# A change to a kernel

A Trainium2 kernel in raw Bass for eight cores. Each change is traced through the code before it is run; then its result is given, and at the end why.

## The inputs

From the reference program:

~~~python
D_MODEL = 2048
BATCH = 4
SEQ = 2048
DEPTH = 1
D_MIX = D_MODEL
HEAD_DIM = 64
D_ATTN = D_MIX // 2
N_Q_HEADS = D_ATTN // HEAD_DIM
N_KV_HEADS = 2
Q_PER_KV = N_Q_HEADS // N_KV_HEADS
D_KV = N_KV_HEADS * HEAD_DIM
WINDOW = 128
BLOCK = WINDOW
D_SGU = D_MIX - D_ATTN
SGU_GROUPS = 8
SGU_GROUP_DIM = D_SGU // SGU_GROUPS
CHUNK = 128
D_IN = D_ATTN + 2 * D_KV + D_ATTN + 3 * D_SGU
EPS = 1e-6
def setup_inputs(seed: int = 0) -> dict:
    key = jax.random.key(seed)
    ks = jax.random.split(key, 14)
    f32 = jnp.float32
    x = jax.random.normal(ks[0], (BATCH, SEQ, D_MODEL), f32)
    c = jax.random.normal(ks[1], (BATCH, D_MODEL), f32)
    norm_g = 1.0 + 0.05 * jax.random.normal(ks[2], (DEPTH, D_MODEL), f32)
    w_ada = 0.5 * D_MODEL ** -0.5 * jax.random.normal(ks[3], (DEPTH, D_MODEL, 3 * D_MODEL), f32)
    b_ada = 0.02 * jax.random.normal(ks[4], (DEPTH, 3 * D_MODEL), f32)
    w_in = D_MODEL ** -0.5 * jax.random.normal(ks[5], (DEPTH, D_MODEL, D_IN), f32)
    attn_sinks = 0.5 * jax.random.normal(ks[6], (DEPTH, N_Q_HEADS), f32)
    sgu_ln_g = 1.0 + 0.05 * jax.random.normal(ks[7], (DEPTH, D_SGU), f32)
    sgu_ln_b = 0.02 * jax.random.normal(ks[8], (DEPTH, D_SGU), f32)
    sgu_w = CHUNK ** -0.5 * jax.random.normal(ks[9], (DEPTH, SGU_GROUPS, CHUNK, CHUNK), f32)
    sgu_b = 1.0 + 0.1 * jax.random.normal(ks[10], (DEPTH, SGU_GROUPS, CHUNK), f32)
    w_out = D_MIX ** -0.5 * jax.random.normal(ks[11], (DEPTH, D_MIX, D_MODEL), f32)
    final_g = 1.0 + 0.05 * jax.random.normal(ks[12], (D_MODEL,), f32)
    return {"x": x, "c": c, "norm_g": norm_g, "w_ada": w_ada, "b_ada": b_ada,
            "w_in": w_in, "attn_sinks": attn_sinks, "sgu_ln_g": sgu_ln_g,
            "sgu_ln_b": sgu_ln_b, "sgu_w": sgu_w, "sgu_b": sgu_b, "w_out": w_out,
            "final_g": final_g}
~~~

## The kernel

This version passes the check below. Parts that the changes do not touch are left out, as marked.

~~~python
import numpy as np
import concourse.bass as bass
import concourse.mybir as mybir
from concourse.bass_utils import run_bass_kernel_spmd
F32 = mybir.dt.float32
BF16 = mybir.dt.bfloat16
U32 = mybir.dt.uint32
ALU = mybir.AluOpType
AF = mybir.ActivationFunctionType
AX = mybir.AxisListType
D = 2048
T = 1024
TH = T + 128
NB = 8
D_IN = 5376
EPS = 1e-6
NCORES = 8
NEG = -1e30
Q0, U0, K0, V0, V1, GA0, VS0, GS0, OUT0 = 0, 8, 16, 17, 18, 19, 27, 35, 43
NU = 32
SC0, SH0, CO0, GT0 = 0, 4, 8, 13
SHM, COM, GTM = 4, 5, 6
SHIFT_AT = {9: 4, 12: 5, 16: 6}
GATE_AT = {23: 0, 28: 1, 30: 2, 33: 3}
OUTS = [(b, h) for h in range(2) for b in range(3)] + [(b, h) for b in range(3, 8) for h in range(2)]
FIN = [max(j for j, o in enumerate(OUTS) if o[0] == b) for b in range(8)]
MIX_AT = {42: 0, 43: 1, 44: 2, 47: 3, 49: 4, 51: 5, 53: 6, 55: 7}
PARTS = [(j, g) for j in range(2) for g in (0, 2, 1, 3)] + [(j, g) for j in range(2) for g in range(4, 8)]
PARTS += [(2, g) for g in (0, 2, 1, 3, 4, 5, 6, 7)] + [(3, g) for g in (2, 3, 0, 4, 5, 1, 6, 7)]
SUMS = [(j, g) for j, g in PARTS if g >= 2]
def alike(i):
    return sum((SUMS[k][0] == 0) == (SUMS[i][0] == 0) for k in range(i))
def unit(i):
    half, r = i // 16, i % 16
    return r // 4, 4 * half + r % 4
STEP_POS = [(int(20.5 + 0.7 * k), int((20.5 + 0.7 * k) % 1 * 16)) for k in range(10)]
# ... lines 37 to 39 left out
def steps(g, ends):
    return [k for k, (sg, kc) in enumerate(STEP_POS) if sg == g and (kc == 15) == ends]
def pr(g):
    return g % 2
def done(g):
    return g + 1 if g < 2 else g - 5
def build_nc():
    nc = bass.Bass("TRN2", target_bir_lowering=False)
    def din(name, shape):
        return nc.dram_tensor(name, list(shape), F32, kind="ExternalInput").ap()
# ... lines 50 to 63 left out
    y_d = nc.dram_tensor("y", [T, D], F32, kind="ExternalOutput").ap()
    def shaped(ap, dims):
        if len(dims) == 1:
            return ap
        names = "abcd"[:len(dims)]
        sizes = dict(zip(names, dims))
        return ap.rearrange("p (%s) -> p %s" % (" ".join(names), " ".join(names)), **sizes)
    def own(name, dims, dtype, parts=128):
        n = int(np.prod(dims))
        return shaped(nc.alloc_sbuf_tensor("sb_" + name, [parts, n], dtype)[:, :], dims)
    def arena(name, nbytes):
        return nc.alloc_sbuf_tensor(name, [128, nbytes // 4], F32)
    def part(ar, off, dims, dtype):
        n = int(np.prod(dims)) * (2 if dtype == BF16 else 4)
        base = ar[:, off // 4:(off + n) // 4]
        if dtype == BF16:
            base = base.bitcast(BF16)
        return shaped(base, dims)
    aT_a = arena("aT", 32768)
    aT = part(aT_a, 0, [16, T], BF16)
    xs = [part(aT_a, 8192 * i, [D], F32) for i in range(3)]
    xn = [part(aT_a, 24576 + 4096 * i, [D], BF16) for i in range(2)]
    hT_a = arena("hTa", 36864)
    hT = part(hT_a, 0, [16, TH], BF16)
    fg_bc = part(hT_a, 0, [D], F32)
    xd = [part(hT_a, 8192 + 8192 * i, [D], F32) for i in range(3)]
    tmp = [part(hT_a, 32768 + 2048 * i, [512], F32) for i in range(2)]
    qT_a = arena("qT", 16384)
    qT = part(qT_a, 0, [8, T], BF16)
    Wnat = part(qT_a, 0, [8, 128], F32)
    Wtmp = part(qT_a, 4096, [8, 128], F32)
    vn_a = arena("vn", 16384)
    vn = part(vn_a, 0, [8, 1024], BF16)
    sq = part(vn_a, 0, [D], BF16)
    bl = part(vn_a, 4096, [1024], F32)
    br = part(vn_a, 8192, [1024], F32)
    ring_a = arena("ring", 65536)
    ring = [part(ring_a, s * 16384, [16, 512], BF16) for s in range(4)]
    gate_a = arena("gatea", 8192)
    gate_bc = part(gate_a, 0, [D], F32)
    ring += [part(aT_a, 0, [16, 512], BF16), part(vn_a, 0, [16, 512], BF16), part(gate_a, 0, [16, 256], BF16)]
    acc = [part(aT_a, 16384 + 4096 * i, [T], F32) for i in range(4)] + [part(gate_a, 4096 * i, [T], F32) for i in range(2)]
    kdup = own("kdup", [2, TH], BF16)
    V = own("V", [9, 128], BF16)
    R = own("R", [8, 128], F32)
    WT = own("WT", [8, 128], BF16)
    P = own("P", [3, 4, 132], BF16)
    PTc = own("PTc", [2, 4, 128], BF16)
    PTp = own("PTp", [2, 4, 128], BF16)
    mrow_a = arena("mrow", 4096)
    modrow = part(mrow_a, 0, [2, 512], F32)
    tnh_a = arena("tnha", 4096)
    tnh = part(tnh_a, 0, [1024], F32)
    mixb = [part(mrow_a, 0, [1024], F32), tnh]
    ident = own("ident", [128], BF16)
    identf = own("identf", [128], F32)
    selmat = own("selmat", [128], F32)
    sel = own("sel", [5], F32)
    onec = own("onec", [1], F32)
    mcur = own("mcur", [128], F32)
    mjc = own("mjc", [128], BF16)
    mjp = own("mjp", [128], BF16)
    neg0 = own("neg0", [256], BF16)
    cact_a = arena("cacta", 1152)
    cact = part(cact_a, 0, [16, 36], BF16)
    sqo = part(cact_a, 0, [512], BF16)
    shc = own("shc", [16, 36], BF16)
    qb = own("qb", [8], F32)
    ub = own("ub", [8], F32)
    kb = own("kb", [2], F32)
    c16 = part(hT_a, 0, [128], F32)[0:16]
    b48 = part(hT_a, 512, [128], F32)[0:48]
    ng16 = part(hT_a, 1024, [128], F32)[0:16]
    lg8 = part(hT_a, 1536, [128], F32)[0:8]
    cst = own("cst", [88], F32)
    cT, badaT, ngT, lgT = cst[:, 0:16], cst[:, 16:64], cst[:, 64:80], cst[:, 80:88]
    tT = own("tT", [16], F32)
    cs = own("cs", [16], BF16)
    modT = own("modT", [32], F32)
    geff = own("geff", [16], F32)
    ssq = own("ssq", [16], F32)
    rtmp = own("rtmp", [16], F32)
    rstd = own("rstd", [16], F32)
    fss = own("fss", [8, 4], F32)
    fsum = own("fsum", [8], F32)
    frt = own("frt", [8], F32)
    frs = own("frs", [8], F32)
    mhalf = own("mhalf", [1], F32)
    lnst = own("lnst", [8, 16], F32)
    sinkb = own("sinkb", [16], F32)
    hp = own("hp", [1], F32)
    nmax = own("nmax", [3, 4], F32)
    den = own("den", [3, 4], F32)
    rden = own("rden", [3, 4], F32)
    pp = [nc.alloc_psum_tensor("pp%d" % i, [128, 1024], F32) for i in range(4)]
    def pair(i):
        return pp[i][:, :]
    def pair_bf(i):
        return pp[i][:, :].bitcast(BF16).rearrange("p (c t) -> p c t", t=128)
    def bank(i, a=0, b=512, p=(0, 128)):
        return pp[i // 2][p[0]:p[1], (i % 2) * 512 + a:(i % 2) * 512 + b]
    SC = pp[2][:, :].rearrange("p (h k) -> p h k", h=4)
    PT = bank(6).bitcast(BF16)[:, 0:512].rearrange("p (h q) -> p h q", h=4)
    PV = bank(7, 0, 256)
    def sl(i, n=128):
        return slice(i * n, i * n + n)
    def sem(name):
        return nc.alloc_semaphore(name)
    d_c, d_cst, d_w, d_hp, d_gb, d_fg = sem("d_c"), sem("d_cst"), sem("d_w"), sem("d_hp"), sem("d_gb"), sem("d_fg")
    d_x = [sem("d_x%d" % i) for i in range(3)]
    d_ring = [sem("d_ring%d" % i) for i in range(7)]
    d_xd = [sem("d_xd%d" % i) for i in range(3)]
    d_od = [sem("d_od%d" % i) for i in range(3)]
    pe_su, pe_xt, pe_ada, pe_mt, pe_g = sem("pe_setup"), sem("pe_xt"), sem("pe_ada"), sem("pe_modt"), sem("pe_group")
    pe_S, pe_T, pe_PV, pe_mix, pe_sel, pe_o = sem("pe_scores"), sem("pe_ptrans"), sem("pe_pv"), sem("pe_mix"), sem("pe_gatesel"), sem("pe_out")
    act_gr, act_h = sem("act_gaterow"), sem("act_h")
    act_su, act_sq, act_ev, act_mr, act_t = sem("act_setup"), sem("act_sq"), sem("act_hT"), sem("act_modrow"), sem("act_tanh")
    act_q, act_u, act_hs, act_k, act_e, act_fs = sem("act_q"), sem("act_u"), sem("act_shift"), sem("act_k"), sem("act_exp"), sem("act_fsq")
    dve_su, dve_xn, dve_ev, dve_mod, dve_h = sem("dve_setup"), sem("dve_xn"), sem("dve_hT"), sem("dve_mod"), sem("dve_h")
    dve_q, dve_k, dve_v, dve_ga, dve_gs, dve_u = sem("dve_q"), sem("dve_k"), sem("dve_v"), sem("dve_ga"), sem("dve_gs"), sem("dve_u")
    dve_hs, dve_cb, dve_us = sem("dve_shift"), sem("dve_corr"), sem("dve_ugate")
    pe_sp, act_sp, dve_sp = sem("pe_part"), sem("act_part"), sem("dve_part")
    dve_bs, dve_ag, dve_ln, pool_gt, dve_mx = sem("dve_bnstats"), sem("dve_bnaggr"), sem("dve_ln"), sem("pool_gate"), sem("dve_mixadd")
    dve_cp, dve_max, dve_rd, act_n, dve_pt, dve_at = sem("dve_sel"), sem("dve_max"), sem("dve_rden"), sem("act_norm"), sem("dve_pt"), sem("dve_attn")
    dve_m, dve_a, dve_fr, dve_o = sem("dve_outmul"), sem("dve_resid"), sem("dve_fsum"), sem("dve_y")
    pool_su, pool_rt, pool_rs, pool_e, pool_ln = sem("pool_setup"), sem("pool_rtmp"), sem("pool_rstd"), sem("pool_eps"), sem("pool_lnrstd")
    pool_mix, pool_ml, pool_a, pool_ft, pool_fr = sem("pool_mix"), sem("pool_mixlast"), sem("pool_resid"), sem("pool_ftmp"), sem("pool_frstd")
    def wcol(dram, c0, n=512):
        return dram[:, c0:c0 + n].rearrange("(k p) n -> p k n", p=128)
    XD = ((act_sq, 9), (dve_xn, 9))
    tiles = [("sc0", 1, ()), ("q0", 0, ()), ("sc1", 3, ()), ("q1", 2, ()),
             ("sc2", 1, ((pe_ada, 1),)), ("sc3", 5, ((act_sq, 9), (pe_su, 4))), ("u0", 4, XD),
             ("sh0", 1, ((pe_ada, 3),)), ("u1", 3, ((pe_ada, 2),)), ("sh1", 5, ((pe_ada, 4),)),
             ("kv", 6, ((dve_sp, 36),)), ("sh2", 1, ((pe_ada, 5),)), ("sh3", 5, ((pe_ada, 6),)),
             ("ga0", 1, ((pe_ada, 7),)), ("ga1", 5, ((pe_ada, 8),)), ("g0", 0, ((pe_ada, 9),)),
             ("vs0", 3, ((pe_ada, 12),)), ("vs1", 2, ((pe_ada, 10),)), ("g1", 1, ((pe_g, done(GA0 + 3)),)),
             ("g2", 0, ((pe_ada, 14),)), ("gs0", 1, ((pe_ada, 15),)), ("g3", 0, ((pe_ada, 16),)),
             ("gs1", 0, ((pe_ada, 17),)), ("w0", 3, ((pe_g, done(GS0 - 1)),)), ("w1", 2, ((pe_g, done(GS0 - 1)),)),
             ("w2", 1, ((pe_g, done(GS0 + 3)),)), ("w3", 0, ((pe_g, done(OUT0 - 1)),))]
    tile_at = {}
    uses = [0] * 7
    for name, slot, free in tiles:
        uses[slot] += 1
        tile_at[name] = (slot, 16 * uses[slot], free)
    src_of = {}
    for j in range(4):
        src_of["sh%d" % j] = wcol(wada_d, 512 * j)
        src_of["sc%d" % j] = wcol(wada_d, 2048 + 512 * j)
        src_of["g%d" % j] = wcol(wada_d, 4096 + 512 * j)
        src_of["w%d" % j] = wcol(wout_d, 512 * j)
    for j in range(2):
        src_of["q%d" % j] = wcol(win_d, 512 * j)
        src_of["ga%d" % j] = wcol(win_d, 1280 + 512 * j)
        src_of["u%d" % j] = wcol(win_d, 2304 + 512 * j)
        src_of["vs%d" % j] = wcol(win_d, 3328 + 512 * j)
        src_of["gs%d" % j] = wcol(win_d, 4352 + 512 * j)
    src_of["kv"] = wcol(win_d, 1024, 256)
    def emptied(e, g):
        if g < U0:
            e.wait_ge(act_q if g == 0 else dve_q, 1)
# ... lines 224 to 241 left out
    def shifted(e, c):
        if c % 3 == 2:
            e.wait_ge(act_hs, c // 3 + 1)
        else:
            e.wait_ge(dve_hs, c + 1 - (c + 1) // 3)
    with nc.Block() as block:
# ... lines 248 to 283 left out
        def _(e):
            def load(name):
                slot, _, free = tile_at[name]
                for s, v in free:
                    e.wait_ge(s, v)
                e.dma_start(out=ring[slot], in_=src_of[name]).then_inc(d_ring[slot], 16)
# ... lines 290 to 313 left out
            for b in range(9):
                e.wait_ge(act_sq, b + 1)
                e.tensor_scalar(out=rtmp[:, b:b + 1], in0=ssq[:, b:b + 1], scalar1=1.0 / D, scalar2=EPS,
                                op0=ALU.mult, op1=ALU.add).then_inc(pool_rt, 1)
                e.wait_ge(pool_rt, b + 1)
                e.tensor_tensor(out=rstd[:, b:b + 1], in0=rtmp[:, b:b + 1], in1=mhalf, op=ALU.pow).then_inc(pool_rs, 1)
# ... lines 320 to 323 left out
            def gate(t):
                e.wait_ge(act_gr, t + 1)
                e.wait_ge(d_gb, 16)
                o = gate_bc[:, sl(t, 512)]
                e.tensor_tensor(out=o, in0=o, in1=modrow[:, t % 2], op=ALU.add).then_inc(pool_gt, 1)
# ... lines 329 to 332 left out
            for b in range(NB):
                e.wait_ge(dve_ag, b + 1)
                e.tensor_scalar(out=lnst[:, b, 14:15], in0=lnst[:, b, 13:14], scalar1=1.0, scalar2=EPS,
                                op0=ALU.mult, op1=ALU.add).then_inc(pool_e, 1)
                e.wait_ge(pool_e, b + 1)
                e.tensor_tensor(out=lnst[:, b, 15:16], in0=lnst[:, b, 14:15], in1=mhalf, op=ALU.pow).then_inc(pool_ln, 1)
# ... lines 339 to 349 left out
            def mix(b):
                e.wait_ge(dve_mx, b + 1)
                m = mixb[b % 2].rearrange("p (a b) -> p a b", a=8)
                n = 7 if b == 0 else 8
                e.wait_ge(dve_us, n)
                e.tensor_tensor(out=aT[:, 8:8 + n, sl(b)], in0=m[:, 0:n], in1=aT[:, 8:8 + n, sl(b)],
                                op=ALU.mult).then_inc(pool_mix, 1)
                if b == 0:
                    e.wait_ge(dve_us, 8)
                    e.tensor_tensor(out=aT[:, 15, sl(b)], in0=m[:, 7], in1=aT[:, 15, sl(b)],
                                    op=ALU.mult).then_inc(pool_ml, 1)
            def norm(b):
                e.wait_ge(dve_fr, b + 1)
                e.tensor_scalar(out=frt[:, b:b + 1], in0=fsum[:, b:b + 1], scalar1=1.0 / D, scalar2=EPS,
                                op0=ALU.mult, op1=ALU.add).then_inc(pool_ft, 1)
                e.wait_ge(pool_ft, b + 1)
                e.tensor_tensor(out=frs[:, b:b + 1], in0=frt[:, b:b + 1], in1=mhalf, op=ALU.pow).then_inc(pool_fr, 1)
# ... lines 367 to 382 left out
        def _(e):
            def copy(out, in_, scale=1.0):
                return e.activation(out=out, in_=in_, func=AF.Copy, scale=scale)
# ... lines 386 to 393 left out
            def square(b):
                e.wait_ge(d_x[b % 3], 16 * (b // 3 + 1))
                if b >= 1:
                    e.wait_ge(act_sq, b)
                e.activation(out=sq, in_=xs[b % 3], func=AF.Square, accum_out=ssq[:, b:b + 1]).then_inc(act_sq, 1)
            def mod_row(m, rows, src):
                e.wait_ge(pe_ada, rows)
                if m >= 2:
                    e.wait_ge(*((pe_mt, m - 1) if m < GTM + 2 else (pool_gt, m - GTM - 1)))
                copy(modrow[:, m % 2], src).then_inc(act_mr, 1)
            def scale(j):
                e.wait_ge(dve_mod, 2 * j + 2)
                if j == 0:
                    e.wait_ge(dve_ev, 9)
                    e.wait_ge(act_ev, 9)
                c = 4 * j + 3
                copy(hT[:, c], hT[:, c], geff[:, c:c + 1]).then_inc(act_h, 1)
            def add_shift(c):
                e.wait_ge(dve_mod, 9)
                e.wait_ge(pe_g, done(V1))
                e.activation(out=hT[:, c], in_=hT[:, c], func=AF.Identity, bias=modT[:, c:c + 1]).then_inc(act_hs, 1)
            def first_part(g):
                for h in range(2):
                    e.wait_ge(pe_sp, 2 * SUMS.index((0, g)) + h + 1)
                    copy(acc[g - 2][:, sl(h, 512)], bank(4 + h), 0.125).then_inc(act_sp, 1)
            square(0)
            for b in range(9):
                if b < 8:
                    square(b + 1)
                e.wait_ge(pe_xt, b + 1)
                copy(hT[:, 0:8, sl(b)], pair_bf(b % 2)[:, 0:8, :]).then_inc(act_ev, 1)
                if b == 6:
                    e.wait_ge(pool_su, 16)
                    copy(WT, Wtmp, 0.5).then_inc(act_su, 1)
                if b == 7:
                    mod_row(0, SC0 + 1, bank(6))
            scale(0)
            e.wait_ge(pe_su, 4)
            copy(R.rearrange("p a b -> p (a b)"), pair(2), 0.5).then_inc(act_su, 1)
            first_part(2)
            first_part(3)
            mod_row(1, SC0 + 2, bank(6))
            scale(1)
            for g in range(4, 8):
                first_part(g)
            for j in range(2, 4):
                mod_row(j, SC0 + j + 1, bank(6))
                scale(j)
            e.wait_ge(pe_g, done(0))
            copy(qT[:, 0], pair(0), 0.125).then_inc(act_q, 1)
            for g in range(U0, GA0):
                if g % 2 == 0 and g < K0:
                    e.wait_ge(pe_g, done(g))
                    copy(aT[:, g], pair(pr(g))).then_inc(act_u, 1)
                if g == K0:
                    e.wait_ge(pe_g, done(K0))
                    for half in range(2):
                        copy(kdup[64 * half:64 * half + 64, 0, 128:TH], pp[pr(K0)][0:64, :]).then_inc(act_k, 1)
                if g == V0:
                    e.wait_ge(pe_g, done(V0))
                    for half in range(2):
                        copy(kdup[64 * half:64 * half + 64, 0, 0:128], bank(2 * pr(V0), 0, 128, p=(0, 64))).then_inc(act_k, 1)
            mod_row(SHM, SH0 + 4, bank(6))
            for c in range(2, 16, 3):
                add_shift(c)
            mod_row(COM, CO0 + 5, bank(4))
            def exps(i):
                if 1 <= i <= NU:
                    e.wait_ge(dve_rd, i)
                    for k in range(4):
                        e.activation(out=P[:, (i - 1) % 3, k, 0:128], in_=P[:, (i - 1) % 3, k, 0:128], func=AF.Copy,
                                     scale=rden[:, (i - 1) % 3, k:k + 1]).then_inc(act_n, 1)
                if i >= NU:
                    return
                e.wait_ge(dve_max, i + 1)
                if i >= 3:
                    e.wait_ge(pe_T, i - 2)
                    e.wait_ge(dve_rd, i - 2)
                for k in range(4):
                    e.activation(out=P[:, i % 3, k, 0:129], in_=SC[:, k, 0:129], func=AF.Exp,
                                 bias=nmax[:, i % 3, k:k + 1], accum_out=den[:, i % 3, k:k + 1]).then_inc(act_e, 1)
            tan = 0
            for g in range(GA0, OUT0):
                for k in steps(g, False):
                    if g not in GATE_AT or STEP_POS[k][1] <= 9:
                        exps(k)
                if g in GATE_AT:
                    t = GATE_AT[g]
                    mod_row(GTM + t, GT0 + t + 1, bank(2 * (1 - pr(g))))
                    e.wait_ge(pe_sel, t + 1)
                    copy(modrow[:, t % 2], bank(2 * (1 - pr(g)) + 1), 0.5).then_inc(act_gr, 1)
                    for k in steps(g, False):
                        if STEP_POS[k][1] > 9:
                            exps(k)
                if g < VS0 or g >= GS0:
                    e.wait_ge(pe_g, done(g))
                    e.wait_ge(dve_ga, min(tan, 8))
                    if tan >= 9:
                        e.wait_ge(dve_us, tan - 8)
                    e.activation(out=tnh, in_=pair(pr(g)), func=AF.Tanh, scale=0.5).then_inc(act_t, 1)
                    tan += 1
                for k in steps(g, True):
                    exps(k)
            for j, (b, h) in enumerate(OUTS):
                for k in steps(OUT0 + j, True):
                    exps(k)
                for i in range(2):
                    n, bt = 2 * j + i, 2 * h + i
                    if n == 31:
                        e.wait_ge(dve_a, 1)
                    else:
                        e.wait_ge(pool_a, n + 1)
                    if n >= 1:
                        e.wait_ge(act_fs, n)
                    e.activation(out=sqo, in_=xd[b % 3][:, sl(bt, 512)], func=AF.Square,
                                 accum_out=fss[:, b, bt:bt + 1]).then_inc(act_fs, 1)
        @block.vector
        def _(e):
            def tt(out, in0, in1, op):
                return e.tensor_tensor(out=out, in0=in0, in1=in1, op=op)
            def cp(out, in_):
                return e.tensor_copy(out=out, in_=in_)
            def ts(out, in0, s1, s2, op0, op1):
                return e.tensor_scalar(out=out, in0=in0, scalar1=s1, scalar2=s2, op0=op0, op1=op1)
            def stt(out, in0, s, in1, op0, op1):
                return e.scalar_tensor_tensor(out=out, in0=in0, scalar=s, in1=in1, op0=op0, op1=op1)
# ... lines 520 to 526 left out
            e.tensor_reduce(out=sel, in_=identf.rearrange("p (r j) -> p j r", r=4)[:, 0:5, :], axis=AX.X, op=ALU.add)
            cp(ident, identf).then_inc(dve_su, 1)
            e.wait_ge(act_su, 1)
            stt(cs, tT, 1.0, cT, ALU.add, ALU.mult).then_inc(dve_su, 1)
            e.wait_ge(dve_su, 4)
            cp(cact[:, :, 4], cs).then_inc(dve_su, 1)
            def normal(b):
                e.wait_ge(pool_rs, b + 1)
                if b >= 2:
                    e.wait_ge(pe_xt, b - 1)
                ts(xn[b % 2], xs[b % 3], rstd[:, b:b + 1], None, ALU.mult, ALU.bypass).then_inc(dve_xn, 1)
            normal(0)
            for b in range(9):
# ... lines 540 to 550 left out
            e.wait_ge(d_hp, 32)
            ts(neg0[:, 0:128], hp[:, 0:1].broadcast_to([128, 128]), -1.0, -NEG, ALU.add, ALU.mult).then_inc(dve_su, 1)
            def scale(j):
                c0 = 16 + 4 * j
                e.wait_ge(pe_mt, j + 1)
                stt(modT[:, c0:c0 + 4], bank(7, c0, c0 + 4), 0.5, badaT[:, c0:c0 + 4], ALU.mult, ALU.add).then_inc(dve_mod, 1)
                e.wait_ge(dve_mod, 2 * j + 1)
                stt(geff[:, 4 * j:4 * j + 4], modT[:, c0:c0 + 4], 1.0, ngT[:, 4 * j:4 * j + 4],
                    ALU.add, ALU.mult).then_inc(dve_mod, 1)
                e.wait_ge(dve_mod, 2 * j + 2)
                e.wait_ge(act_ev, 9)
                e.wait_ge(dve_ev, 9)
                for c in range(4 * j, 4 * j + 3):
                    ts(hT[:, c], hT[:, c], geff[:, c:c + 1], None, ALU.mult, ALU.bypass).then_inc(dve_h, 1)
            def add_part(j, g):
                last = SUMS.index((j - 1, g))
                for h in range(2):
                    e.wait_ge(pe_sp, 2 * SUMS.index((j, g)) + h + 1)
                    e.wait_ge(act_sp if j == 1 else dve_sp, 2 * alike(last) + h + 1)
                    a = acc[g - 2][:, sl(h, 512)]
                    stt(qT[:, g, sl(h, 512)] if j == 3 else a, bank(4 + h), 0.125, a, ALU.mult,
                        ALU.add).then_inc(dve_sp, 1)
            scale(0)
            scale(1)
            for j in range(1, 4):
# ... lines 576 to 579 left out
                if j == 3:
                    e.wait_ge(pe_g, done(1))
                    ts(qT[:, 1], pair(1), 0.125, None, ALU.mult, ALU.bypass).then_inc(dve_q, 1)
            for g in range(U0, GA0):
                if g % 2 == 1 and g < K0:
# ... lines 585 to 590 left out
                if g == V0:
                    e.wait_ge(pe_g, done(V0))
                    for half in range(2):
                        cp(kdup[64 * half:64 * half + 64, 1, 0:128], bank(2 * pr(V0), 0, 128, p=(64, 128))).then_inc(dve_k, 1)
                    ts(V[:, 0:4].rearrange("p a b -> p (a b)"), bank(2 * pr(V0) + 1), 0.5, None, ALU.mult,
                       ALU.bypass).then_inc(dve_v, 1)
                    e.wait_ge(act_k, 4)
                    ts(V[:, 8], bank(2 * pr(V0), 128, 256), 0.5, None, ALU.mult, ALU.bypass).then_inc(dve_v, 1)
                if g == V1:
                    e.wait_ge(pe_g, done(V1))
                    ts(V[:, 4:8].rearrange("p a b -> p (a b)"), bank(2 * pr(V1)), 0.5, None, ALU.mult,
                       ALU.bypass).then_inc(dve_v, 1)
            e.wait_ge(pe_mt, SHM + 1)
            stt(modT[:, 0:16].rearrange("p (j m) -> p j m", j=4), bank(7, 0, 16).rearrange("p (m j) -> p j m", j=4), 0.5,
                badaT[:, 0:16].rearrange("p (j m) -> p j m", j=4), ALU.mult, ALU.add).then_inc(dve_mod, 1)
            e.wait_ge(dve_mod, 9)
            cp(shc[:, :, 4], modT[:, 0:16]).then_inc(dve_mod, 1)
            e.wait_ge(pe_g, done(V1))
            for c in range(16):
                if c % 3 != 2:
                    ts(hT[:, c], hT[:, c], modT[:, c:c + 1], None, ALU.add, ALU.bypass).then_inc(dve_hs, 1)
            e.wait_ge(pe_mt, COM + 1)
            terms = bank(7, 32, 52).rearrange("p (m j) -> p j m", j=5)
            ts(qb.rearrange("p (j m) -> p j m", j=2), terms[:, 1:3], 0.125, None, ALU.mult, ALU.bypass).then_inc(dve_cb, 1)
            cp(kb, bank(7, 56, 58)).then_inc(dve_cb, 1)
            cp(ub.rearrange("p (j m) -> p j m", j=2), terms[:, 3:5]).then_inc(dve_cb, 1)
            e.wait_ge(dve_cb, 2)
            e.wait_ge(act_q, 1)
            e.wait_ge(act_k, 4)
            e.wait_ge(dve_k, 4)
            e.wait_ge(dve_sp, 36)
            e.wait_ge(dve_q, 1)
            for g in range(2):
                ts(kdup[:, g], kdup[:, g], kb[:, g:g + 1], None, ALU.add, ALU.bypass).then_inc(dve_cb, 1)
            for c in range(8):
                ts(qT[:, c], qT[:, c], qb[:, c:c + 1], None, ALU.add, ALU.bypass).then_inc(dve_cb, 1)
            e.wait_ge(dve_v, 3)
            stt(V, bank(6, 0, 128).unsqueeze(1).broadcast_to([128, 9, 128]), 0.5, V, ALU.mult, ALU.add).then_inc(dve_cb, 1)
            mcur_b = mcur.bitcast(U32).unsqueeze(1).broadcast_to([128, 4, 128])
            mjc_b = mjc.unsqueeze(1).broadcast_to([128, 4, 128])
            mjp_b = mjp.unsqueeze(1).broadcast_to([128, 4, 128])
            def select_max(i):
                ghp, n = unit(i)
                e.wait_ge(pe_S, i + 1)
                e.copy_predicated(out=SC[:, :, 0:128], mask=mcur_b, data=SC[:, :, 128:256]).then_inc(dve_cp, 1)
                e.wait_ge(dve_cp, 2 * i + 1)
                s4 = 4 * ghp
                cp(SC[:, :, 128:129].rearrange("p (a b) o -> p a b o", a=2),
                   sinkb[:, s4:s4 + 4].rearrange("p (b a) -> p a b", a=2).unsqueeze(3)).then_inc(dve_cp, 1)
                e.wait_ge(dve_cp, 2 * i + 2)
                if i >= 3:
                    e.wait_ge(act_e, 4 * (i - 2))
                e.tensor_reduce(out=nmax[:, i % 3], in_=SC[:, :, 0:129], axis=AX.X, op=ALU.max,
                                negate=True).then_inc(dve_max, 1)
            def invert(i):
                e.wait_ge(act_e, 4 * i + 4)
                if i >= 3:
                    e.wait_ge(act_n, 4 * (i - 2))
                e.reciprocal(out=rden[:, i % 3], in_=den[:, i % 3]).then_inc(dve_rd, 1)
            def split(i):
                e.wait_ge(pe_T, i + 1)
                if i >= 2:
                    e.wait_ge(pe_PV, i - 1)
                tt(PTc[:, i % 2], PT, mjc_b, ALU.mult).then_inc(dve_pt, 1)
                tt(PTp[:, i % 2], PT, mjp_b, ALU.mult).then_inc(dve_pt, 1)
            def gated(i):
                ghp, n = unit(i)
                e.wait_ge(pe_PV, i + 1)
                e.wait_ge(dve_ga, 2 * ghp + 2)
                o = aT[:, 2 * ghp:2 * ghp + 2, sl(n)]
                tt(o, PV.rearrange("p (c q) -> p c q", c=2), o, ALU.mult).then_inc(dve_at, 1)
            def attend(s):
                if 0 <= s - 1 < NU:
                    invert(s - 1)
                if s < NU:
                    select_max(s)
                if 0 <= s - 3:
                    gated(s - 3)
                if 0 <= s - 2 < NU:
                    split(s - 2)
            def mix_add(g):
                b = MIX_AT[g]
                e.wait_ge(pe_mix, b + 1)
                if b == 1:
                    e.wait_ge(dve_us, 8)
                if b >= 2:
                    e.wait_ge(pool_mix, b - 1)
                    e.wait_ge(pool_ml, 1)
                p = 1 - pr(g)
                for c in range(8):
                    m = stt(mixb[b % 2][:, sl(c)], pp[p][:, sl(c)], lgT[:, c:c + 1], R[:, c], ALU.mult, ALU.add)
                m.then_inc(dve_mx, 1)
            tan = 0
            for g in range(GA0, OUT0):
                for k in steps(g, False):
                    if g not in MIX_AT or STEP_POS[k][1] <= 4:
                        attend(k)
                if g in MIX_AT:
                    mix_add(g)
                    for k in steps(g, False):
                        if STEP_POS[k][1] > 4:
                            attend(k)
                if g < VS0:
                    c = g - GA0
                    tan += 1
                    e.wait_ge(act_t, tan)
                    stt(aT[:, c], tnh, 1.0, pair(pr(g)), ALU.add, ALU.mult).then_inc(dve_ga, 1)
                elif g < GS0:
                    b = g - VS0
                    e.wait_ge(pe_g, done(g))
# ... lines 701 to 704 left out
                    e.wait_ge(pool_ln, b + 1)
                    ts(vn[:, b], pair(pr(g)), lnst[:, b, 12:13], lnst[:, b, 15:16], ALU.subtract, ALU.mult).then_inc(dve_ln, 1)
                else:
                    c = g - GS0
                    tan += 1
                    e.wait_ge(act_t, tan)
                    stt(tnh, tnh, 1.0, pair(pr(g)), ALU.add, ALU.mult).then_inc(dve_gs, 1)
                    e.wait_ge(dve_gs, c + 1)
                    stt(aT[:, 8 + c], aT[:, 8 + c], ub[:, c:c + 1], tnh, ALU.add, ALU.mult).then_inc(dve_us, 1)
                for k in steps(g, True):
                    attend(k)
            def out_scale(j, i):
                n, bt = 2 * j + i, 2 * OUTS[j][1] + i
                e.wait_ge(pe_o, n + 1)
                e.wait_ge(pool_gt, 4)
                if n >= 2:
                    e.wait_ge(pool_a, n - 1)
                tt(tmp[n % 2], bank(2 * pr(OUT0 + j) + i), gate_bc[:, sl(bt, 512)], ALU.mult).then_inc(dve_m, 1)
            def norm_sum(b):
                e.wait_ge(act_fs, 2 * FIN[b] + 2)
                e.tensor_reduce(out=fsum[:, b:b + 1], in_=fss[:, b], axis=AX.X, op=ALU.add).then_inc(dve_fr, 1)
            for j in range(16):
# ... lines 727 to 732 left out
                out_scale(j, 1)
                for k in steps(OUT0 + j, True):
                    attend(k)
                for f in range(NB):
                    if FIN[f] == j - 1:
                        e.wait_ge(pool_fr, f + 1)
                        e.wait_ge(d_fg, 16)
                        o = xd[f % 3]
                        stt(o, o, frs[:, f:f + 1], fg_bc, ALU.mult, ALU.mult).then_inc(dve_o, 1)
            e.wait_ge(dve_m, 32)
            tt(xd[1][:, sl(3, 512)], xd[1][:, sl(3, 512)], tmp[1], ALU.add).then_inc(dve_a, 1)
            norm_sum(7)
            e.wait_ge(pool_fr, 8)
            for q in range(4):
                o = xd[1][:, sl(q, 512)]
                stt(o, o, frs[:, 7:8], fg_bc[:, sl(q, 512)], ALU.mult, ALU.mult).then_inc(dve_o, 1)
        @block.tensor
        def _(e):
            def mm(out, lhs, rhs, start, stop):
                return e.matmul(out, lhsT=lhs, rhs=rhs, start=start, stop=stop)
            def tile(name):
                slot, count, _ = tile_at[name]
                e.wait_ge(d_ring[slot], count)
                return ring[slot]
# ... lines 757 to 759 left out
            for src, k in ((c16, 16), (b48, 48), (ng16, 16), (lg8, 8)):
                t = e.transpose(out=bank(7, col, col + k), in_=src, identity=identf[0:k, 0:k])
                col += k
            t.then_inc(pe_su, 1)
            e.wait_ge(dve_su, 3)
            def row(name, lhs, b, j=0, first=True, last=True):
                w = tile(name)
                for kc in range(16):
                    r = 32 * (kc % 4)
                    m = mm(bank(b, 0, 256 if name == "kv" else 512, p=(r, r + 32)), lhs[:, kc, 4 - j:36 - j], w[:, kc],
                           first and kc < 4, last and kc >= 12)
                m.then_inc(pe_ada, 1)
            def cols(m, col, n):
                e.wait_ge(act_mr, m + 1)
                for c in range(4):
                    i = mm(bank(7, col + n * c, col + n * c + n), modrow[:, m % 2, sl(c)], sel[:, 0:n], True, True)
                return i
            def scale_row(j):
                if j >= 1:
                    e.wait_ge(act_mr, j)
                row("sc%d" % j, cact, 6)
            def scale_cols(j):
                if j >= 1:
                    e.wait_ge(dve_mod, 2 * j - 1)
                cols(j, 16 + 4 * j, 1).then_inc(pe_mt, 1)
            for b in range(9):
# ... lines 786 to 789 left out
                for c in range(16):
                    t = e.transpose(out=pair_bf(b % 2)[:, c, :], in_=xn[b % 2][:, sl(c)], identity=ident)
                t.then_inc(pe_xt, 1)
                if b == 2:
                    e.wait_ge(d_w, 16)
                    for g in range(8):
                        t = e.transpose(out=pp[2][:, sl(g)], in_=Wnat[:, g], identity=identf)
                    t.then_inc(pe_su, 1)
                if b == 6:
                    e.wait_ge(pool_su, 16)
                    for h in range(2):
                        m = mm(bank(4 + h, 0, 512, p=(0, 1)), onec,
                               Wtmp[:, 4 * h:4 * h + 4].rearrange("p a b -> p (a b)"), True, True)
                    m.then_inc(pe_su, 1)
                if b == 7:
# ... lines 805 to 808 left out
            for g in range(8):
                m = mm(pp[2][:, sl(g)], bl[0:2, sl(g)], br[0:2, sl(g)], True, True)
            m.then_inc(pe_su, 1)
            def part_of(j, g):
                w = tile("q%d" % (g // 4))
                n = SUMS.index((j, g)) if g >= 2 else 0
                for h in range(2):
                    b = 4 + h if g >= 2 else 2 * g + h
                    if g >= 2 and n >= 1:
                        e.wait_ge(dve_sp if SUMS[n - 1][0] else act_sp, 2 * alike(n - 1) + h + 1)
                    for kc in range(4 * j, 4 * j + 4):
                        e.wait_ge(*((dve_h, 3 * j + kc % 4 + 1) if kc % 4 < 3 else (act_h, j + 1)))
                        m = mm(bank(b), w[:, kc, sl(g % 4)], hT[:, kc, 128 + h * 512:640 + h * 512],
                               kc == 0 or g >= 2 and kc % 4 == 0, kc == 15 or g >= 2 and kc % 4 == 3)
                    if g >= 2:
                        m.then_inc(pe_sp, 1)
                if g < 2 and j == 3:
                    m.then_inc(pe_g, 1)
            e.wait_ge(act_ev, 9)
            e.wait_ge(dve_ev, 9)
            for i, (j, g) in enumerate(PARTS):
                if i == 1:
                    e.wait_ge(act_su, 3)
                if i == 4:
                    scale_row(1)
                    scale_cols(1)
                if g == 6 and 1 <= j < 3:
                    scale_row(j + 1)
                if g == 7 and 1 <= j < 3:
                    scale_cols(j + 1)
                part_of(j, g)
            def scores(i):
                ghp, n = unit(i)
                g, c0 = ghp // 2, 2 * ghp
                if i == 0:
                    e.wait_ge(dve_cb, 14)
                    e.wait_ge(dve_su, 8)
                else:
                    e.wait_ge(act_e, 4 * i)
                if n == 0:
                    for b in range(2):
                        mm(SC[:, 2 * b:2 * b + 2], ident, neg0.unsqueeze(1).broadcast_to([128, 2, 256]), True, False)
                for c in range(2):
                    for r in range(2):
                        rows = slice(64 * r, 64 * r + 64)
                        m = mm(SC[:, 2 * r + c, :], qT[rows, c0 + c, sl(n)], kdup[rows, g, n * 128:n * 128 + 256],
                               n > 0, n > 0 or c == 1)
                m.then_inc(pe_S, 1)
            def turn(i):
                e.wait_ge(act_n, 4 * i + 4)
                if i >= 1:
                    e.wait_ge(dve_pt, 2 * i)
                for k in range(4):
                    t = e.transpose(out=PT[:, k, :], in_=P[:, i % 3, k, 0:128], identity=ident)
                t.then_inc(pe_T, 1)
            def values(i):
                ghp, n = unit(i)
                g = ghp // 2
                e.wait_ge(dve_pt, 2 * i + 2)
                if i >= 1:
                    e.wait_ge(dve_at, i)
                for kb, src in ((0, PTp), (1, PTc)):
                    for r in range(2):
                        m = mm(PV[64 * r:64 * r + 64, :], V[:, n + kb, 64 * g:64 * g + 64],
                               src[:, i % 2, 2 * r:2 * r + 2].rearrange("p a b -> p (a b)"), kb == 0, kb == 1)
                m.then_inc(pe_PV, 1)
            def attend(s):
                if 0 <= s - 3:
                    values(s - 3)
                if 0 <= s - 2 < NU:
                    turn(s - 2)
                if s < NU:
                    scores(s)
            def terms():
                e.wait_ge(dve_mod, 9)
                cols(COM, 32, 5)
                for g in range(2):
                    for half in range(2):
                        mm(bank(7, 56 + g, 57 + g, p=(64 * half, 64 * half + 64)),
                           modrow[:, COM % 2, 64 * g:64 * g + 64], sel[:, 0:1], True, True)
                mm(bank(6, 0, 128), selmat, modrow[:, COM % 2, 128:256], True, True).then_inc(pe_mt, 1)
            def beside(g, kc):
                if g == GA0 and kc == 4:
                    terms()
                if g in GATE_AT and kc == 9:
                    emptied(e, g - 1)
                    row("g%d" % GATE_AT[g], cact, 2 * (1 - pr(g)))
                for k in steps(g, kc == 15):
                    if kc == STEP_POS[k][1]:
                        attend(k)
                if g in GATE_AT and kc == 13:
                    t = GATE_AT[g]
                    e.wait_ge(act_mr, GTM + t + 1)
                    mm(bank(2 * (1 - pr(g)) + 1), selmat, modrow[:, t % 2], True, True).then_inc(pe_sel, 1)
                if g in MIX_AT and kc == (4 if g < OUT0 else 12):
                    b, p = MIX_AT[g], 1 - pr(g)
                    emptied(e, g - 1)
                    for c in range(8):
                        m = mm(pp[p][:, sl(c)], vn[:, b, sl(c)], WT[:, c], True, True)
                    m.then_inc(pe_mix, 1)
            def begin(g):
                emptied(e, g - 8 if g < U0 + 2 else g - 2)
                if g - 1 in GATE_AT:
                    e.wait_ge(act_gr, GATE_AT[g - 1] + 1)
                if g - 1 in MIX_AT:
                    e.wait_ge(dve_mx, MIX_AT[g - 1] + 1)
            def fm(g, name, j):
                w = tile(name)
                begin(g)
                for kc in range(16):
                    if g == GA0:
                        shifted(e, kc)
                    for h in range(2):
                        m = mm(bank(2 * pr(g) + h), w[:, kc, sl(j)], hT[:, kc, 128 + h * 512:640 + h * 512],
                               kc == 0, kc == 15)
                    if kc < 15:
# ... lines 925 to 927 left out
            def shift_row(g):
                if g in SHIFT_AT:
                    j = SHIFT_AT[g] - SH0
                    if j == 0:
                        e.wait_ge(act_mr, SHM)
                    row("sh%d" % j, cact, 6, j, j == 0, False)
# ... lines 934 to 943 left out
            def vblock(b, out):
                for kc in range(16):
                    m = mm(out, hT[:, kc, sl(b)], w[:, kc, 128:256], kc == 0, kc == 15)
                return m
# ... lines 948 to 961 left out
            e.wait_ge(dve_sp, 36)
            row("q0", shc, 4, 1, True, False)
            row("q1", shc, 4, 2, False, False)
            row("u0", shc, 4, 3, False, False)
# ... lines 966 to 982 left out
            for j, (b, h) in enumerate(OUTS):
# ... lines 984 to 986 left out
                if j == 0:
                    for k0, k1 in ((0, 8), (8, 15), (15, 16)):
# ... lines 989 to 992 left out
                        for t in range(2):
# ... lines 994 to 998 left out
                            if k1 == 16:
                                m.then_inc(pe_o, 1)
                else:
                    for t in range(2):
                        w = tile("w%d" % (2 * h + t))
                        for kc in range(16):
# ... lines 1005 to 1007 left out
                            if t == 0 and kc < 15:
                                beside(g, kc)
                        m.then_inc(pe_o, 1)
                beside(g, 15)
    return nc
_MASKS = None
def _masks(has_prev):
    j = np.arange(128)[:, None]
    i = np.arange(128)[None, :]
    mp = (j > i).astype(np.float32)
    mc = (j <= i).astype(np.float32)
    m0 = mp * (1.0 if has_prev else 0.0)
    return np.ascontiguousarray(np.stack([m0, mp, mc], axis=1).reshape(128, 3 * 128))
def kernel(x, c, norm_g, w_ada, b_ada, w_in, attn_sinks, sgu_ln_g, sgu_ln_b, sgu_w, sgu_b, w_out, final_g):
    x = np.asarray(x, np.float32)
    B, S, _ = x.shape
# ... lines 1024 to 1057 left out
~~~

## The check

Each version is built for the chip and then run in the instruction-level simulator with its race detector on. The run must end, and the outputs must be finite and agree with the reference within bounds. A version can fail by a data race, a semaphore race, a deadlock, NaN or inf, wrong values, a read of memory that it has not written, or a refusal by the build. The simulator fills memory that was never written with NaN and refuses most reads of bytes that still belong to an earlier tile.

## Change 1, to the kernel above

~~~diff
--- before.py
+++ after.py
@@ -107,7 +107,7 @@
     V = own("V", [9, 128], BF16)
     R = own("R", [8, 128], F32)
     WT = own("WT", [8, 128], BF16)
-    P = own("P", [3, 4, 132], BF16)
+    P = own("P", [3, 4, 144], BF16)
     PTc = own("PTc", [2, 4, 128], BF16)
     PTp = own("PTp", [2, 4, 128], BF16)
     mrow_a = arena("mrow", 4096)
@@ -163,19 +163,19 @@
     def bank(i, a=0, b=512, p=(0, 128)):
         return pp[i // 2][p[0]:p[1], (i % 2) * 512 + a:(i % 2) * 512 + b]
     SC = pp[2][:, :].rearrange("p (h k) -> p h k", h=4)
-    PT = bank(6).bitcast(BF16)[:, 0:512].rearrange("p (h q) -> p h q", h=4)
     PV = bank(7, 0, 256)
     def sl(i, n=128):
         return slice(i * n, i * n + n)
     def sem(name):
         return nc.alloc_semaphore(name)
+    d_pt = [sem("d_pt%d" % i) for i in range(3)]
     d_c, d_cst, d_w, d_hp, d_gb, d_fg = sem("d_c"), sem("d_cst"), sem("d_w"), sem("d_hp"), sem("d_gb"), sem("d_fg")
     d_x = [sem("d_x%d" % i) for i in range(3)]
     d_ring = [sem("d_ring%d" % i) for i in range(7)]
     d_xd = [sem("d_xd%d" % i) for i in range(3)]
     d_od = [sem("d_od%d" % i) for i in range(3)]
     pe_su, pe_xt, pe_ada, pe_mt, pe_g = sem("pe_setup"), sem("pe_xt"), sem("pe_ada"), sem("pe_modt"), sem("pe_group")
-    pe_S, pe_T, pe_PV, pe_mix, pe_sel, pe_o = sem("pe_scores"), sem("pe_ptrans"), sem("pe_pv"), sem("pe_mix"), sem("pe_gatesel"), sem("pe_out")
+    pe_S, pe_PV, pe_mix, pe_sel, pe_o = sem("pe_scores"), sem("pe_pv"), sem("pe_mix"), sem("pe_gatesel"), sem("pe_out")
     act_gr, act_h = sem("act_gaterow"), sem("act_h")
     act_su, act_sq, act_ev, act_mr, act_t = sem("act_setup"), sem("act_sq"), sem("act_hT"), sem("act_modrow"), sem("act_tanh")
     act_q, act_u, act_hs, act_k, act_e, act_fs = sem("act_q"), sem("act_u"), sem("act_shift"), sem("act_k"), sem("act_exp"), sem("act_fsq")
@@ -463,11 +463,17 @@
                     for k in range(4):
                         e.activation(out=P[:, (i - 1) % 3, k, 0:128], in_=P[:, (i - 1) % 3, k, 0:128], func=AF.Copy,
                                      scale=rden[:, (i - 1) % 3, k:k + 1]).then_inc(act_n, 1)
+                    e.wait_ge(act_n, 4 * i)
+                    if i >= 3:
+                        e.wait_ge(pe_PV, i - 2)
+                    for k in range(4):
+                        e.dma_start(out=PTc[:, (i - 1) % 2, k], in_=P[:, (i - 1) % 3, k, 0:128],
+                                    transpose=True).then_inc(d_pt[(i - 1) % 3], 16)
                 if i >= NU:
                     return
                 e.wait_ge(dve_max, i + 1)
                 if i >= 3:
-                    e.wait_ge(pe_T, i - 2)
+                    e.wait_ge(d_pt[i % 3], 64 * (i // 3))
                     e.wait_ge(dve_rd, i - 2)
                 for k in range(4):
                     e.activation(out=P[:, i % 3, k, 0:129], in_=SC[:, k, 0:129], func=AF.Exp,
@@ -648,11 +654,12 @@
                     e.wait_ge(act_n, 4 * (i - 2))
                 e.reciprocal(out=rden[:, i % 3], in_=den[:, i % 3]).then_inc(dve_rd, 1)
             def split(i):
-                e.wait_ge(pe_T, i + 1)
+                e.wait_ge(d_pt[i % 3], 64 * (i // 3 + 1))
                 if i >= 2:
                     e.wait_ge(pe_PV, i - 1)
-                tt(PTc[:, i % 2], PT, mjc_b, ALU.mult).then_inc(dve_pt, 1)
-                tt(PTp[:, i % 2], PT, mjp_b, ALU.mult).then_inc(dve_pt, 1)
+                tt(PTp[:, i % 2], PTc[:, i % 2], mjp_b, ALU.mult).then_inc(dve_pt, 1)
+                e.wait_ge(dve_pt, 2 * i + 1)
+                tt(PTc[:, i % 2], PTc[:, i % 2], mjc_b, ALU.mult).then_inc(dve_pt, 1)
             def gated(i):
                 ghp, n = unit(i)
                 e.wait_ge(pe_PV, i + 1)
@@ -854,13 +861,6 @@
                         m = mm(SC[:, 2 * r + c, :], qT[rows, c0 + c, sl(n)], kdup[rows, g, n * 128:n * 128 + 256],
                                n > 0, n > 0 or c == 1)
                 m.then_inc(pe_S, 1)
-            def turn(i):
-                e.wait_ge(act_n, 4 * i + 4)
-                if i >= 1:
-                    e.wait_ge(dve_pt, 2 * i)
-                for k in range(4):
-                    t = e.transpose(out=PT[:, k, :], in_=P[:, i % 3, k, 0:128], identity=ident)
-                t.then_inc(pe_T, 1)
             def values(i):
                 ghp, n = unit(i)
                 g = ghp // 2
@@ -875,8 +875,6 @@
             def attend(s):
                 if 0 <= s - 3:
                     values(s - 3)
-                if 0 <= s - 2 < NU:
-                    turn(s - 2)
                 if s < NU:
                     scores(s)
             def terms():
~~~

### Trace

**Step 1. Hunks in order.**
- `P` row width goes from 132 to 144 bf16. The shape is now [3,4,144].
- `PT` (PSUM bank 6) is removed. Semaphores `d_pt[0..2]` are added and `pe_T` is removed.
- ACT `exps`: after scaling unit i-1 it waits `act_n`, waits `pe_PV`, then issues four transposing DMAs from `P[:, (i-1)%3, k, 0:128]` to `PTc[:, (i-1)%2, k]`. Each adds 16 to `d_pt[(i-1)%3]`. The wait guarding reuse of P becomes `d_pt`.
- DVE `split`: it waits `d_pt`, writes `PTp` from `PTc`, waits on itself, then masks `PTc` in place.
- PE: `turn` and its call in `attend` are removed.

**Step 2. Space.** P grows from 3168 to 3456 bytes.
- Arenas aT, hT, qT, vn, ring and gate: 32768+36864+16384+16384+65536+8192 = 176128.
- kdup 4608, V 2304, R 4096, WT 2048, P 3456, PTc and PTp 4096, mrow and tnh 8192 bring 204928.
- ident 256, identf 512, selmat 512, sel 20, onec 4, mcur 512, mjc 256, mjp 256, neg0 512 bring 207768.
- cacta 1152, shc 1152, qb 32, ub 32, kb 8, cst 352 bring 210496.
- tT 64, cs 32, modT 128, geff, ssq, rtmp and rstd 256 bring 210976.
- fss 128, fsum, frt and frs 96, mhalf 4, lnst 512, sinkb 64, hp 4, three of 48 bring 211928.

Rounding the small tensors to 32 bytes adds 168, giving 212096. The Trainium skill's SBUF page gives about 208 KiB usable, which is 212992. It fits, by several hundred bytes. The listed semaphores come to 90, under the 256 on the core, of which some are reserved.

**Step 3. Is the transposing DMA legal?** The Trainium skill's DMA page asks for an HWDGE queue, a 2-byte dtype, an SBUF destination, a partition count that is a multiple of 16, and 32-byte alignment. The issuer is the ACT block, the dtype is bf16, both sides are [128,128], and the destination is SBUF. A P row is 288 bytes = 9·32 and a slot is 1152 = 36·32. With the old 132 a row was 264 bytes, not aligned. Every tensor allocated ahead of P has a size that is a multiple of 32, as does P itself, so P and PTc keep alignment if allocation is sequential. PTc rows are 256 bytes. No accumulation or cast is asked for.

The same page warns that transposes on two streams corrupt each other. All of these come from ACT, one stream, and the printed code has no other DMA transpose. The queue lines at 248-283 are left out. No collective or remote write is printed either.

**Step 4. Does the DMA read P only after the scaling has landed?** Issue order on ACT would not ensure that for a DMA. Scaling of unit i-1 adds four to `act_n`, so after it the count is 4i. The added `e.wait_ge(act_n, 4 * i)` asks exactly that: i=1 asks 4, i=17 asks 68, i=32 asks 128. Columns 0:128 were all written by the exps and rescaled, and columns 129:143 are never read. Closed by that wait.

**Step 5. Can exps overwrite P while a DMA still reads it?** Unit i reuses the slot of unit i-3. The wait is `d_pt[i%3] >= 64*(i//3)`. For i=3 that is `d_pt[0]>=64`, the four DMAs of unit 0. For i=4 it is `d_pt[1]>=64`, unit 1. For i=16 it is `d_pt[1]>=320`, units 1, 4, 7, 10, 13, five units. For i=31 it is `d_pt[1]>=640`, ten units 1..28. The full count is required, so partial increments from engines cannot pass it.

**Step 6. Can increments of different units mix on one d_pt?** Unit i adds to `d_pt[i%3]` from exps(i+1), after exps(i) has waited for all of unit i-3, so only four DMAs are in flight per semaphore. The DVE wait in split(i) is 64*(i//3+1). Unit i+3 is issued in exps(i+4), after `pe_PV >= i+2`, which is values(i+1), which follows split(i+1) and so the split(i) wait. No later increment can meet an earlier wait. The hazard the DMA page describes for several transfers on one semaphore does not arise, because the whole sum is awaited.

**Step 7. Is PTc free when a DMA writes it?** exps(i) handles unit u=i-1 in slot u%2. The previous holder is u-2=i-3, last read by values(i-3), which brings `pe_PV` to i-2. The wait asks i-2 for i>=3: i=3 asks 1, i=32 asks 30. For i=1 and 2 the slots are unused. The DVE in-place write of unit i-3 precedes values(i-3) through `dve_pt >= 2(i-3)+2`. Ordered.

**Step 8. split itself.** The first `tt` brings `dve_pt` to 2i+1 and the wait asks 2i+1, so the in-place write starts after PTp's read of PTc finished. The second brings 2i+2, which values(i) awaits. PTp's old reader values(i-2) is covered by `pe_PV >= i-1`. In-place `tt` reads and writes the same element positions. Operands are all bf16 in SBUF. DMA output PTc[key,k,q] has the layout PT had, so the masks match and the values are equal.

**Step 9. Waits lost with turn.** PE lost `act_n >= 4i+4` and `dve_pt >= 2i`. The second protected PT, which is gone. The first guarded reading P, now ACT's own wait. values(i) still learns of ACT through `d_pt` to DVE to `dve_pt`. scores(i) keeps `act_e >= 4i`, and bank 7's reuse keeps `dve_at`. The printed code names neither `pe_T` nor `PT` any more. emptied is partly left out and no claim rests on it.

**Step 10. Does the new ACT wait close a cycle?** exps(i) waits values(i-3), issued in PE attend(i) ahead of scores(i). exps(i) already waits `dve_max` i+1, which needs scores(i), so for i<32 nothing stronger is asked. values(i-3) needs split(i-3), in DVE attend(i-1), which needs the DMA from exps(i-2). values also needs gated(i-4), in DVE attend(i-1). All are earlier steps.

At i=32 the wait is new: values(29), in PE attend(32), needs split(29) in DVE attend(31) and the DMAs of exps(30). PE reaches step 32 using group work that precedes ACT's work at that step. Later positions of STEP_POS are left out, but the same list serves all engines. split(30), in DVE attend(32), needs exps(31). split(31), in DVE attend(33), needs the exps(32) DMAs. No cycle.

**Step 11. Weighing.** No fault was found. The riskiest new access is the DMA write into PTc while PE may still read the slot, closed by `e.wait_ge(pe_PV, i - 2)`. What remains is the builder's treatment of an SBUF-to-SBUF transposing DMA and the unseen queue lines. The forecast is that the version passes.

Verdict before the run: it passes the check (chance of passing: 77 in 100).

### Result

The version passed the check. It also gave the right result on a Trainium2 chip.

## Why change 1 passed

A near version failed with a semaphore race:

~~~text
SemaphoreRace: DVE (I-1582) waits for semaphore $100 d_pt >= 64, which can be met by Activation (I-563) (incremented it to 16), Activation (I-564) (incremented it to 32), Activation (I-565) (incremented it to 48), Activation (I-566) (incremented it to 64) and also by Activation (I-564) (incremented it to 32), Activation (I-565) (incremented it to 48), Activation (I-566) (incremented it to 64), Activation (I-578) (incremented it to 80): on hardware the wait may pass after either.
~~~

From that version to this one:

~~~diff
--- before.py
+++ after.py
@@ -169,5 +169,5 @@
     def sem(name):
         return nc.alloc_semaphore(name)
-    d_pt = sem("d_pt")
+    d_pt = [sem("d_pt%d" % i) for i in range(3)]
     d_c, d_cst, d_w, d_hp, d_gb, d_fg = sem("d_c"), sem("d_cst"), sem("d_w"), sem("d_hp"), sem("d_gb"), sem("d_fg")
     d_x = [sem("d_x%d" % i) for i in range(3)]
@@ -469,10 +469,10 @@
                     for k in range(4):
                         e.dma_start(out=PTc[:, (i - 1) % 2, k], in_=P[:, (i - 1) % 3, k, 0:128],
-                                    transpose=True).then_inc(d_pt, 16)
+                                    transpose=True).then_inc(d_pt[(i - 1) % 3], 16)
                 if i >= NU:
                     return
                 e.wait_ge(dve_max, i + 1)
                 if i >= 3:
-                    e.wait_ge(d_pt, 64 * (i - 2))
+                    e.wait_ge(d_pt[i % 3], 64 * (i // 3))
                     e.wait_ge(dve_rd, i - 2)
                 for k in range(4):
@@ -655,5 +655,5 @@
                 e.reciprocal(out=rden[:, i % 3], in_=den[:, i % 3]).then_inc(dve_rd, 1)
             def split(i):
-                e.wait_ge(d_pt, 64 * i + 64)
+                e.wait_ge(d_pt[i % 3], 64 * (i // 3 + 1))
                 if i >= 2:
                     e.wait_ge(pe_PV, i - 1)
~~~

The weakest place is the count of the transposing DMAs. Four are issued per unit on ACT and land later, while ACT may already issue the next unit's four. In the version that passed they add to `d_pt[(i - 1) % 3]`, and split waits `d_pt[i % 3]` for `64 * (i // 3 + 1)`.

The next adder to unit i's semaphore is unit i+3. Its DMAs are issued in exps(i+4), after `e.wait_ge(pe_PV, i - 2)` has asked for i+2. That count needs values(i+1), hence split(i+1), which follows split(i)'s wait on DVE. So only the four wanted DMAs can satisfy each wait.

The near version had one `d_pt`. Its message shows the DVE wait for 64 met by I-563 to I-566, or by I-564 to I-566 with I-578. I-578 brings the count to 80, the fifth addition of 16, so it is the first DMA of unit 1; exps(2) issues that unit without a `pe_PV` wait, so nothing holds it behind split(0)'s wait or behind unit 0's four additions.

The deciding rule comes from the message. The Trainium skill's DMA page agrees: transfers in flight that share a semaphore can fill the count before the earlier one has landed, and it advises one semaphore per in-flight slot. Four on one semaphore are safe here because their whole sum is awaited.

The trace in hindsight. The forecast was right, and for the real reason. Step 6 decided it: it asked whether units can mix on one `d_pt`, and answered with `pe_PV >= i+2` and split's order. The near version had the same waits and order, but with one `d_pt` its next adder was unit i+1, issued in exps(i+2) after a wait for at most `pe_PV >= i`, which reaches neither split(i) nor the landing of unit i's DMAs. Steps 5 and 7 closed the reuse of P and PTc with correct counts (`d_pt[1]>=320` is five units, `d_pt[1]>=640` ten).



Step 3 left the queue lines unseen and step 10 rested partly on positions of STEP_POS that are left out. The pass settles the doubt about the builder and the SBUF-to-SBUF transposing DMA, and shows no deadlock; the separate chip run settles the values on hardware.

To carry over. When a change moves a repeated hand-off to DMAs counted on a semaphore, check for each wait which later DMA could add to that semaphore before the wait passes. Give each in-flight slot its own semaphore, or find the wait that holds the next adder back, behind the wait in question or behind the additions that it counts.
